# A change to a kernel

A Trainium2 kernel in Tile. Each change is traced through the code before it is run; then its result is given, and at the end why.

## The inputs

From the reference program:

~~~python
D_MODEL = 1024
BATCH = 1
SEQ = 1024
DEPTH = 2
N_META = 16
D_MIX = D_MODEL
ATTN_WIDTH = D_MIX // 2
CONV_CH = D_MIX - ATTN_WIDTH
N_ATTN_HEADS = 4
V_HEAD_DIM = ATTN_WIDTH // N_ATTN_HEADS
HEAD_DIM = V_HEAD_DIM // 2
QK_WIDTH = N_ATTN_HEADS * 2 * HEAD_DIM
IN_WIDTH = 2 * QK_WIDTH + ATTN_WIDTH + 2 * CONV_CH
CONV_WIDTH = 31
D_FF = -(-8 * D_MODEL // (3 * 256)) * 256
ROPE_THETA = 10000.0
Q_BLOCK = 128
NORM_EPS = 1e-5
kernel_name = "hybrid_diffattn_conformer_conv_swiglu"
_drawn_inputs = setup_inputs
def setup_inputs(seed: int = 0) -> dict:
    key = jax.random.key(seed)
    ks = jax.random.split(key, 20)
    f = jnp.float32
    nrm = lambda k, shape, s: jax.random.normal(k, shape, f) * s
    return {
        "x": nrm(ks[0], (BATCH, SEQ, D_MODEL), 1.0),
        "meta_tokens": nrm(ks[1], (N_META, D_MODEL), 1.0),
        "norm1_g": 1.0 + nrm(ks[2], (DEPTH, D_MODEL), 0.02),
        "w_in": nrm(ks[3], (DEPTH, D_MODEL, IN_WIDTH), D_MODEL ** -0.5),
        "b_glu": nrm(ks[4], (DEPTH, 2 * CONV_CH), 0.02),
        "conv_w": nrm(ks[5], (DEPTH, CONV_WIDTH, CONV_CH), CONV_WIDTH ** -0.5),
        "conv_b": nrm(ks[6], (DEPTH, CONV_CH), 0.02),
        "conv_ln_g": 1.0 + nrm(ks[7], (DEPTH, CONV_CH), 0.02),
        "conv_ln_b": nrm(ks[8], (DEPTH, CONV_CH), 0.02),
        "lam_q1": nrm(ks[9], (DEPTH, HEAD_DIM), 0.1),
        "lam_k1": nrm(ks[10], (DEPTH, HEAD_DIM), 0.1),
        "lam_q2": nrm(ks[11], (DEPTH, HEAD_DIM), 0.1),
        "lam_k2": nrm(ks[12], (DEPTH, HEAD_DIM), 0.1),
        "subln_g": 1.0 + nrm(ks[13], (DEPTH, V_HEAD_DIM), 0.02),
        "w_out": nrm(ks[14], (DEPTH, D_MIX, D_MODEL), D_MIX ** -0.5),
        "norm2_g": 1.0 + nrm(ks[15], (DEPTH, D_MODEL), 0.02),
        "w_gate_up": nrm(ks[16], (DEPTH, D_MODEL, 2 * D_FF), D_MODEL ** -0.5),
        "w_down": nrm(ks[17], (DEPTH, D_FF, D_MODEL), D_FF ** -0.5),
        "final_g": 1.0 + nrm(ks[18], (D_MODEL,), 0.02),
    }
def setup_inputs(seed=0):
    import zlib
    import numpy as np
    out = dict(_drawn_inputs(seed))
    spreads = {}
    factors = {'b_glu': 4.189,
     'conv_ln_g': 4.256,
     'conv_ln_b': 4.811,
     'lam_q1': 4.018,
     'subln_g': 3.867,
     'norm2_g': 3.143,
     'final_g': 2.916}
    for name, (base, spread) in spreads.items():
        noise = np.random.default_rng([zlib.crc32(name.encode()), seed]).standard_normal(out[name].shape)
        drawn = base * np.exp(spread * noise) if base else spread * noise
        out[name] = __import__('jax').numpy.asarray(drawn.astype(out[name].dtype))
    for name, factor in factors.items():
        out[name] = (out[name] * factor).astype(out[name].dtype)
    return out
~~~

## The kernel

This version passes the check below.

~~~python
import math
from contextlib import ExitStack
from itertools import chain
import numpy as np
import concourse.bass as bass
import concourse.tile as tile
from concourse import mybir
F32 = mybir.dt.float32
F32R = mybir.dt.float32r
BF16 = mybir.dt.bfloat16
AF = mybir.ActivationFunctionType
ALU = mybir.AluOpType
AX = mybir.AxisListType
P = 128
META = 16
L = 1040
D = 1024
KD = D // P
DEPTH = 2
NH = 4
HD = 64
CCH = 512
CW = 31
DFF = 2816
NF = DFF // P
EPS = 1e-5
GROUPS = ((3, 3, 3, 3, 3, 3, 4), (3, 3, 3, 3, 3, 3, 4))
NQ = 9
KCH = ((0, 400), (400, 912), (912, 1040))
CH0 = ((0, 272), (272, 656), (656, 1040))
CH1 = ((16, 528), (528, 1040))
HALVES = ((0, 528), (528, 1040))
CHF = ((16, 528), (528, 784), (784, 1040))
CHL = ((0, 352), (352, 696), (696, 1040))
SW = 1056
WB = 16
TW = 520
LA = 2
PRODS = ("a11", "s3", "s2", "s1", "a12", "a22", "s4")
OCN = (0, 4, 1, 5, 2, 6, 3, 7)
RA = 2.0
DVEJ = (0, 1)
BGSTEP = 2300.0
AHEAD = 1
CB = 2
SB = 15
PS_BUFS = {"pj": 3, "sc": 3, "tr": 2}
TB = 5
S8 = 8
NS = L // S8
PC = {}
def _cols():
    c = 0
    for l in range(DEPTH):
        for name, n in (("g1", 8), ("g2", 8), ("bglu", 8), ("cb", 4), ("lg", 4), ("lb", 4),
                        ("sub", 1), ("cw", 4 * CW)):
            PC[name, l] = c
            c += n
    PC["fg"] = c
    return c + 8
NPAR = _cols()
def key_chunks(n):
    m = -(-n // 512)
    b = [2 * (j * n // (2 * m)) for j in range(m)] + [n]
    return list(zip(b, b[1:]))
def tok(i):
    return (0, META) if i == 0 else (META + P * (i - 1), META + P * i)
def build(tc, xT, w_in, w_out, w_gu, w_down, params, lams, ctab, consts, tabs, outT):
    nc = tc.nc
    V, S, G, T_ = nc.vector, nc.scalar, nc.gpsimd, nc.tensor
    ctx = ExitStack()
    pool = lambda name, bufs, **kw: ctx.enter_context(tc.tile_pool(name=name, bufs=bufs, **kw))
    cp = pool("cp", 1)
    hp = pool("hp", 1)
    wp = pool("wp", 2)
    sp = pool("sp", 1)
    tp = pool("tp", 1)
    dp = pool("dp", 1, space=bass.MemoryType.DRAM)
    pp = pool("pp", 4, space=bass.MemoryType.PSUM)
    uid = [0]
    def nm(s):
        uid[0] += 1
        return f"{s}{uid[0]}"
    def big(dt=F32):
        return sp.tile([P, SW], dt, tag="S", name=nm("S"), bufs=SB)
    def pair(dt=F32):
        return sp.tile([P, 2, L], dt, tag="ST", name=nm("ST"), bufs=2)
    def ptile():
        return sp.tile([P, L + 4], F32, tag="p", name=nm("p"), bufs=4)
    def accs():
        a, b = pair(), pair()
        return [a[:, 0], a[:, 1], b[:, 0], b[:, 1]] + [ptile()[:, :L] for _ in range(4)]
    def tmp(dt=F32):
        return tp.tile([P, TW], dt, tag="T", name=nm("T"), bufs=TB)
    def slot(dt=F32):
        return wp.tile([P, 4 * P], dt, tag="w", name=nm("w"), bufs=WB)
    phase = []
    def open_phase(name):
        phase.append(ExitStack())
        phase.append(phase[0].enter_context(tc.tile_pool(name=name, bufs=1, reuse_waits="tile")))
    def close_phase():
        phase.pop()
        phase.pop().close()
    def small(n=NQ):
        return tp.tile([P, 16], F32, tag="small", name=nm("s"), bufs=16)
    def ps(tag):
        return pp.tile([P, 512], F32, tag=tag, name=nm(tag), bufs=PS_BUFS[tag])
    par = cp.tile([P, NPAR], F32, name="par")
    con = cp.tile([P, 2 * P + 16], F32, name="con")
    ones = cp.tile([P, P], F32, name="ones")
    onem = cp.tile([P, P], F32, name="onem")
    hh = [hp.tile([P, L], F32R, name=f"hh{k}") for k in range(KD)]
    hl = [hp.tile([P, L], F32R, name=f"hl{k}") for k in range(KD)]
    V.memset(ones, 1.0)
    V.memset(onem, 1.0 / CCH)
    def accum_sq(sqacc, first, src, c0, c1):
        if first:
            S.activation(sqacc[:, c0:c1], src, AF.Square)
        else:
            q = tmp()
            S.activation(q[:, :c1 - c0], src, AF.Square)
            V.tensor_tensor(sqacc[:, c0:c1], sqacc[:, c0:c1], q[:, :c1 - c0], op=ALU.add)
    ident = con[:, 0:P]
    mask = con[:, P:2 * P]
    m16 = con[:, 2 * P:2 * P + 16]
    nc.sync.dma_start(par, params)
    def col(name, l, i=0, n=1):
        c = PC[name, l] if l is not None else PC[name]
        return par[:, c + i:c + i + n]
    def rsqrt_cols(sq, n, blocks=range(NQ)):
        i0, i1 = blocks[0], blocks[-1] + 1
        pst = ps("sc")
        ms = small()
        V.memset(ms, 1.0)
        for i in blocks:
            a, b = tok(i)
            T_.matmul(pst[:b - a, i:i + 1], lhsT=sq[:, a:b], rhs=ones[:, 0:1], start=True, stop=True)
        f0 = max(i0, 1)
        V.tensor_scalar(ms[:, f0:i1], pst[:, f0:i1], 1.0 / n, EPS, op0=ALU.mult, op1=ALU.add)
        if i0 == 0:
            V.tensor_scalar(ms[:META, 0:1], pst[:META, 0:1], 1.0 / n, EPS, op0=ALU.mult, op1=ALU.add)
        rc = small()
        G.tensor_tensor(rc[:, i0:i1], ms[:, i0:i1], mhalf[:, i0:i1], op=ALU.pow)
        return rc
    def spread(rc, blocks=range(NQ), out=None):
        r = big() if out is None else out
        for k0, k1 in KCH:
            bl = [i for i in blocks if k0 <= tok(i)[0] < k1]
            if not bl:
                continue
            pb = ps("sc")
            dg = tmp()
            for i in bl:
                a, b = tok(i)
                n_ = b - a
                V.tensor_scalar(dg[:n_, a - k0:b - k0], ident[:n_, :n_], rc[:n_, i:i + 1], None, op0=ALU.mult)
                T_.matmul(pb[:, a - k0:b - k0], lhsT=ones[:n_, :], rhs=dg[:n_, a - k0:b - k0],
                          start=True, stop=True)
            lo, hi = tok(bl[0])[0], tok(bl[-1])[1]
            S.activation(r[:, lo:hi], pb[:, lo - k0:hi - k0], AF.Copy)
        return r
    mhalf = cp.tile([P, 16], F32, name="mhalf")
    S.activation(mhalf, ones[:, :16], AF.Copy, scale=-0.5)
    def wsplit(src, kn, scale=None, where=None):
        w = []
        for b0 in range(0, kn, 4):
            b1 = min(kn, b0 + 4)
            n = (b1 - b0) * P
            raw = slot()
            rw = raw[:, :n]
            nc.sync.dma_start(rw, src[:, b0:b1, :].rearrange("p k n -> p (k n)"))
            if where is None:
                hi, lo = slot(F32R)[:, :n], slot(F32R)[:, :n]
            else:
                hi, lo = where[:, b0 * P:b1 * P], where[:, (kn + b0) * P:(kn + b1) * P]
            if scale is None:
                S.activation(hi, rw, AF.Copy)
                V.tensor_tensor(lo, rw, hi.bitcast(F32), op=ALU.subtract)
            else:
                S.activation(hi, rw, AF.Copy, scale=scale)
                V.scalar_tensor_tensor(lo, rw, scale, hi.bitcast(F32), op0=ALU.mult, op1=ALU.subtract)
            w += [(hi[:, k * P:(k + 1) * P], lo[:, k * P:(k + 1) * P]) for k in range(b1 - b0)]
        return w
    plan, made = [], {}
    def make_plan(sub_ts):
        for l in range(DEPTH):
            for b in range(20):
                plan.append((("in", l, b), (w_in[l, b], KD), False))
            for n in range(KD):
                plan.append((("oa", l, n), (w_out[l, n, :, 0:4, :], 4, sub_ts[l]), False))
            for n in OCN:
                plan.append((("oc", l, n), (w_out[l, n, :, 4:8, :], 4), False))
            f0 = 0
            for gi, gn in enumerate(GROUPS[l]):
                for n in range(KD):
                    end = l == DEPTH - 1 and gi == len(GROUPS[l]) - 1
                    plan.append((("dn", l, gi, n), (w_down[l, n, :, f0:f0 + gn, :], gn), end and n >= 4))
                f0 += gn
    made_n = [0]
    def make(i):
        while made_n[0] <= i:
            k, args, own = plan[made_n[0]]
            made[k] = wsplit(*args, where=big(F32R) if own else None)
            made_n[0] += 1
    def fetch(*key):
        i = [p[0] for p in plan].index(key)
        make(i)
        j = i + AHEAD
        if j < len(plan) and not (plan[j][0][0] == "dn" and plan[j][0][3] == 0):
            make(j)
        return made.pop(key)
    def prefetch(*key):
        make([p[0] for p in plan].index(key))
    def mm3(out, w, xs, c0, c1):
        n = len(xs)
        for q, (wi, xi) in enumerate(((0, 0), (0, 1), (1, 0))):
            for k in range(n):
                T_.matmul(out, lhsT=w[k][wi], rhs=xs[k][xi][:, c0:c1],
                          start=(q == 0 and k == 0), stop=(q == 2 and k == n - 1))
    def mm3_some(out, w, xs, c0, c1, ks, first, last):
        for k in ks:
            for q, (wi, xi) in enumerate(((0, 0), (0, 1), (1, 0))):
                T_.matmul(out, lhsT=w[k][wi], rhs=xs[k][xi][:, c0:c1],
                          start=(first and q == 0 and k == ks[0]), stop=(last and q == 2 and k == ks[-1]))
    hs = list(zip(hh, hl))
    def split(hi, lo, src):
        S.activation(hi, src, AF.Copy)
        V.tensor_tensor(lo, src, hi.bitcast(F32), op=ALU.subtract)
    def gsplit(hi, lo, src, g):
        S.activation(hi, src, AF.Copy, scale=g)
        V.scalar_tensor_tensor(lo, src, g, hi.bitcast(F32), op0=ALU.mult, op1=ALU.subtract)
    def tt(o, a, b, op):
        V.tensor_tensor(o, a, b, op=op)
    bg, credit = [], [0.0]
    def tick(c):
        credit[0] += c
        while credit[0] >= BGSTEP:
            credit[0] -= BGSTEP
            if bg:
                bg.pop(0)()
    def flush():
        while bg:
            bg.pop(0)()
    def weave(main, filler, ratio):
        tm = tf = 0.0
        for c in main:
            tm += c
            tick(c)
            while tf < tm * ratio:
                x = next(filler, None)
                if x is None:
                    break
                tick(x)
                tf += x
    def drain(*gens):
        for g in gens:
            for c in g:
                tick(c)
    def drain_n(g, n):
        for _ in range(n):
            tick(next(g, 0.0))
    pads, turns = [], [0, 0]
    def make_pads():
        pads[:] = [[phase[1].tile([P, P], F32, tag=f"pad{i}{j}", name=nm("pad")) for j in range(2)]
                   for i in range(2)]
        for t in pads[0] + pads[1]:
            G.memset(t, 0.0)
    def padded(which):
        turns[which] += 1
        return pads[which][turns[which] % 2]
    def project_qk(l, h, cosr, sinr, st, pre=None):
        if pre is None:
            wa = fetch("in", l, 3 * h)
            wb = fetch("in", l, 3 * h + 1)
        else:
            done = []
            for c0, c1 in CH0:
                done.append((ps("pj"), ps("tr")))
            lag = 2
            steps = [(i, k + lag * i) for i in range(2) for k in range(KD)]
            for i, k in sorted(steps, key=lambda t: (t[1], t[0])):
                k -= lag * i
                for q, (x, y) in enumerate(((0, 0), (0, 1), (1, 0))):
                    if True:
                        for c, (c0, c1) in enumerate(CH0):
                            T_.matmul(done[c][i][:, :c1 - c0], lhsT=pre[i][k][x],
                                      rhs=hs[k][y][:, c0:c1], start=(k == 0 and q == 0),
                                      stop=(k == KD - 1 and q == 2))
        st += [pair(F32R) for _ in range(2)]
        if pre is not None:
            ab = [big(), big()]
            for c, (c0, c1) in enumerate(CH0):
                for i in range(2):
                    S.activation(ab[i][:, c0:c1], done[c][i][:, :c1 - c0], AF.Copy)
        for c, (c0, c1) in enumerate(CH0):
            n = c1 - c0
            if pre is None:
                pa, pb = ps("pj"), ps("pj" if h else "tr")
                mm3(pa[:, :n], wa, hs, c0, c1)
            else:
                pa, pb = ab[0][:, c0:c1], ab[1][:, c0:c1]
            t = [tmp() for _ in range(4)]
            tt(t[0][:, :n], pa[:, :n], cosr[:, c0:c1], ALU.mult)
            tt(t[1][:, :n], pa[:, :n], sinr[:, c0:c1], ALU.mult)
            yield 10 * n
            if pre is None:
                mm3(pb[:, :n], wb, hs, c0, c1)
            tt(t[2][:, :n], pb[:, :n], sinr[:, c0:c1], ALU.mult)
            tt(t[3][:, :n], pb[:, :n], cosr[:, c0:c1], ALU.mult)
            tt(t[0][:, :n], t[0][:, :n], t[2][:, :n], ALU.subtract)
            tt(t[1][:, :n], t[1][:, :n], t[3][:, :n], ALU.add)
            for x in range(2):
                split(st[0][:, x, c0:c1], st[1][:, x, c0:c1], t[x][:, :n])
            yield 10 * n
    def make_stacks(st):
        stacks = []
        for c in range(2):
            q = slice(32 * c, 32 * c + 32)
            k = slice(64 + 32 * c, 96 + 32 * c)
            three = []
            for parts in (((0, q), (1, q)), ((0, k), (0, k)), ((1, k), (1, k))):
                s = big(F32R)
                for j, (x, rows) in enumerate(parts):
                    nc.sync.dma_start(s[64 * j:64 * j + 64, :L].bitcast(F32), st[x][rows].bitcast(F32))
                three.append(s)
            stacks.append(three)
        return stacks
    def project_v(l, h, rcol, out):
        wv = fetch("in", l, 3 * h + 2)
        v0 = padded(0)
        vv = big()
        out += [v0, vv]
        def turn(vT, c0, c1):
            s0 = max(c0, META)
            if c0 == 0:
                px = ps("tr")
                T_.transpose(px[:META, :P], vT[:, 0:META], ident)
                S.activation(v0[:META, :], px[:META, :P], AF.Copy, scale=rcol[:META, 0:1])
            px = ps("tr")
            for a in range(s0, c1, P):
                T_.transpose(px[:, a - s0:a - s0 + P], vT[:, a - c0:a - c0 + P], ident)
            for a in range(s0, c1, P):
                i = 1 + (a - META) // P
                S.activation(vv[:, a - META:a - META + P], px[:, a - s0:a - s0 + P], AF.Copy,
                             scale=rcol[:, i:i + 1])
        prev = None
        for c0, c1 in CH0:
            pv = ps("pj")
            mm3(pv[:, :c1 - c0], wv, hs, c0, c1)
            vT = tmp()
            S.activation(vT[:, :c1 - c0], pv[:, :c1 - c0], AF.Copy)
            if prev:
                turn(*prev)
            prev = (vT, c0, c1)
            yield 10 * (c1 - c0) + 300
        turn(*prev)
    def attention(l, h, stacks, v0, vv, nlam, cats, fin):
        q0 = 1 if l == DEPTH - 1 else 0
        oall = big()
        o0 = phase[1].tile([META, P], F32, tag="o0", name=nm("o0"), bufs=2)
        ss = small()
        zz = [small(), small()]
        V.memset(ss, 1.0)
        V.memset(zz[0], 1.0)
        def scores(i):
            qa, qb = tok(i)
            sz = qb - qa
            p = []
            for c in range(2):
                qs, kk, kl = stacks[c]
                pt = ptile()
                nch = 0
                for k0, k1 in key_chunks(qb):
                    n = k1 - k0
                    pc = ps("sc")
                    T_.matmul(pc[:sz, :n], lhsT=qs[:, qa:qb], rhs=kk[:, k0:k1], start=True, stop=False)
                    T_.matmul(pc[:sz, :n], lhsT=qs[:, qa:qb], rhs=kl[:, k0:k1], start=False, stop=True)
                    e = min(k1, qa)
                    if e > k0:
                        V.tensor_scalar(pt[:sz, k0:e], pc[:sz, :e - k0], 1.0, None, op0=ALU.mult, op1=ALU.max,
                                        accum_out=pt[:sz, qb + nch:qb + nch + 1])
                        nch += 1
                V.tensor_tensor(pt[:sz, qa:qb], pc[:sz, qa - k0:n], mask[:sz, :sz], op=ALU.add)
                nmx = small()
                V.tensor_reduce(nmx[:sz, 0:1], pt[:sz, qa:qb + nch], op=ALU.max, axis=AX.X, negate=True)
                S.activation(pt[:sz, :qb], pt[:sz, :qb], AF.Exp, bias=nmx[:sz, 0:1], accum_out=zz[c][:sz, i:i + 1])
                p.append(pt)
            z = small()
            V.reciprocal(z[:sz, 0:1], zz[1][:sz, i:i + 1])
            V.tensor_scalar(z[:sz, 4:5], z[:sz, 0:1], zz[0][:sz, i:i + 1], nlam[:sz], op0=ALU.mult, op1=ALU.mult)
            V.scalar_tensor_tensor(p[0][:sz, :qb], p[1][:sz, :qb], z[:sz, 4:5], p[0][:sz, :qb],
                                   op0=ALU.mult, op1=ALU.add)
            return p[0]
        def turn(i, a):
            qa, qb = tok(i)
            sz = qb - qa
            blocks = []
            gs = [(1, min(4, i + 1))] + [(g, min(g + 4, i + 1)) for g in range(4, i + 1, 4)]
            for g, ge in gs:
                ptg = ps("tr")
                if g == 1:
                    T_.transpose(ptg[:META, 384:384 + sz], a[:sz, 0:META], ident[:sz, :sz])
                    aT0 = padded(1)
                    S.activation(aT0[:META, :sz], ptg[:META, 384:384 + sz], AF.Copy)
                    blocks.append((aT0[:, :sz], v0))
                    if ge <= g:
                        continue
                aT = phase[1].tile([P, 512], F32, tag="aT", name=nm("aT"), bufs=3)
                for j in range(g, ge):
                    ka, kb = tok(j)
                    T_.transpose(ptg[:, (j - g) * P:(j - g + 1) * P], a[:sz, ka:kb], ident[:sz, :sz])
                S.activation(aT[:, :(ge - g) * P], ptg[:, :(ge - g) * P], AF.Copy)
                for j in range(g, ge):
                    blocks.append((aT[:, (j - g) * P:(j - g + 1) * P], vv[:, (j - 1) * P:j * P]))
            return blocks
        def values(i, blocks):
            qa, qb = tok(i)
            sz = qb - qa
            po = ps("tr")
            for j, (lh, rh) in enumerate(blocks):
                T_.matmul(po[:sz, :P], lhsT=lh, rhs=rh, start=(j == 0), stop=(j == len(blocks) - 1))
            dst = o0[:, :] if i == 0 else oall[:, (i - 1) * P:i * P]
            S.activation(dst, po[:sz, :P], AF.Copy)
            S.activation(po[:sz, :P], po[:sz, :P], AF.Square, accum_out=ss[:sz, i:i + 1])
        prev = None
        for i in range(q0, NQ):
            if prev is not None:
                blocks = turn(*prev)
                yield 107 * prev[0] + 107
            a = scores(i)
            yield 4 * tok(i)[1] / 2.4 + 100
            if prev is not None:
                values(prev[0], blocks)
                yield 220 * prev[0] + 220
            prev = (i, a)
        blocks = turn(*prev)
        yield 107 * NQ
        values(prev[0], blocks)
        yield 220 * NQ
        fin.append((q0, ss, zz[0], o0, oall, cats))
    def finalize(q0, ss, z0, o0, oall, cats):
        r0 = small()
        V.reciprocal(r0[:, :NQ], z0[:, :NQ])
        cat = big()
        cats.append(cat)
        f = small()
        tt(f[:, :NQ], r0[:, :NQ], r0[:, :NQ], ALU.mult)
        tt(f[:, :NQ], f[:, :NQ], ss[:, :NQ], ALU.mult)
        V.tensor_scalar(f[:, :NQ], f[:, :NQ], 1.0 / P, EPS, op0=ALU.mult, op1=ALU.add)
        f2 = small()
        G.tensor_tensor(f2[:, :NQ], f[:, :NQ], mhalf[:, :NQ], op=ALU.pow)
        tt(f2[:, :NQ], f2[:, :NQ], r0[:, :NQ], ALU.mult)
        for k0, k1 in KCH:
            pc = ps("tr")
            s0 = k0
            for i in range(q0, NQ):
                a, b = tok(i)
                if a < k0 or a >= k1:
                    continue
                n = b - a
                if i == q0:
                    s0 = a
                src = o0[:, :] if i == 0 else oall[:, (i - 1) * P:i * P]
                V.tensor_scalar(src, src, f2[:n, i:i + 1], None, op0=ALU.mult)
                T_.transpose(pc[:, a - k0:b - k0], src, ident[:n, :n])
            S.activation(cat[:, s0:k1], pc[:, s0 - k0:k1 - k0], AF.Copy)
    def glu(l, j, rs, out):
        z = big()
        ct = None
        if j not in DVEJ:
            ct = phase[1].tile([P, 320], F32, tag="ct", name=nm("ct"), bufs=2)
            nc.sync.dma_start(ct, ctab[l, j])
        out.append((z, ct))
        if j in DVEJ:
            ph = lambda c0, c1: z[:, c0:c1].rearrange("p (n s) -> p n s", s=S8)
        else:
            ph = lambda c0, c1: z[:, :L].rearrange("p (s n) -> p n s", s=S8)[:, c0 // S8:c1 // S8, :]
        ns = lambda t, n: t[:, :n].rearrange("p (n s) -> p n s", s=S8)
        w = fetch("in", l, 12 + 2 * j)
        for c0, c1 in CH0:
            n = c1 - c0
            pa = ps("pj")
            mm3(pa[:, :n], w, hs, c0, c1)
            tt(ph(c0, c1), ns(pa, n), ns(rs[:, c0:c1], n), ALU.mult)
            yield 10 * n
        w = fetch("in", l, 13 + 2 * j)
        for c0, c1 in CH0:
            n = c1 - c0
            pg = ps("pj")
            mm3(pg[:, :n], w, hs, c0, c1)
            t = tmp()
            tt(t[:, :n], pg[:, :n], rs[:, c0:c1], ALU.mult)
            S.activation(t[:, :n], t[:, :n], AF.Sigmoid, bias=col("bglu", l, 4 + j))
            V.scalar_tensor_tensor(ph(c0, c1), ph(c0, c1), col("bglu", l, j), ns(t, n),
                                   op0=ALU.add, op1=ALU.mult)
            yield 10 * n
    def conv_dve(l, j, z, out):
        y = big()
        cw = lambda o: col("cw", l, (CW - 1 - o) * 4 + j)
        bg.append(lambda: V.tensor_scalar(y[:, :L], z[:, :L], cw(0), col("cb", l, j), op0=ALU.mult, op1=ALU.add))
        for o in range(1, CW):
            bg.append(lambda o=o: V.scalar_tensor_tensor(y[:, o:L], z[:, :L - o], cw(o), y[:, o:L],
                                                         op0=ALU.mult, op1=ALU.add))
        bg.append(lambda: S.activation(z[:, :L].rearrange("p (s n) -> p n s", s=S8),
                                       y[:, :L].rearrange("p (n s) -> p n s", s=S8), AF.Copy))
        out[j] = z
    def conv(l, j, z, ct, out):
        xf = big()
        xv = xf.rearrange("p (g n) -> p g n", g=8)
        V.memset(xv[:, :, 0:2], 0.0)
        for g in range(8):
            nc.sync.dma_start(xv[:, g, 2:2 + NS],
                              z[16 * g:16 * g + 16, :L].rearrange("c (s n) -> c s n", s=S8))
        y = big()
        out[j] = y
        py = None
        for g in range(8):
            w = phase[1].tile([P, 5 * P], F32, tag="cw", name=nm("cw"), bufs=CB)
            wv = w[:, :].rearrange("p (d c r) -> p d c r", d=5, c=16)
            a = ct[:, 40 * g:40 * g + 40].rearrange("p (d r) -> p d r", d=5)
            (G if l == 0 and j == 1 else V).tensor_tensor(wv, a.unsqueeze(2).broadcast_to([P, 5, 16, S8]),
                            m16.unsqueeze(1).unsqueeze(3).broadcast_to([P, 5, 16, S8]), op=ALU.mult)
            if g % 3 == 0:
                py = ps("sc")
            o = (g % 3) * NS
            for d in range(5):
                a = 0 if d <= 2 else 2
                T_.matmul(py[:, o + a:o + NS], lhsT=w[:, d * P:(d + 1) * P],
                          rhs=xv[:, g, 2 + a - d:2 + NS - d], start=(d == 0), stop=(d == 4))
            yield 1085
            if g % 3 == 2 or g == 7:
                g0 = g - g % 3
                ysb = tmp()
                S.activation(ysb[:, :o + NS], py[:, :o + NS], AF.Copy)
                for gg in range(g0, g + 1):
                    nc.sync.dma_start(y[16 * gg:16 * gg + 16, :L].rearrange("c (r n) -> c r n", r=S8),
                                      ysb[:, (gg - g0) * NS:(gg - g0 + 1) * NS])
        S.activation(y[:, :L], y[:, :L], AF.Identity, bias=col("cb", l, j))
        yield 0
    def conv_norm(l, ys, cats):
        sq = big()
        for c0, c1 in CHL:
            n = c1 - c0
            pm = ps("sc")
            for j in range(4):
                T_.matmul(pm[:, :n], lhsT=onem, rhs=ys[j][:, c0:c1], start=(j == 0), stop=(j == 3))
            for j in range(4):
                tt(ys[j][:, c0:c1], ys[j][:, c0:c1], pm[:, :n], ALU.subtract)
                accum_sq(sq, j == 0, ys[j][:, c0:c1], c0, c1)
            yield 2400
        rc = rsqrt_cols(sq, CCH)
        yield 3000
        r = spread(rc)
        yield 1500
        for j in range(4):
            tt(ys[j][:, :L], ys[j][:, :L], r[:, :L], ALU.mult)
            c = big()
            S.activation(c[:, :L].rearrange("p (n s) -> p s n", s=S8),
                         ys[j][:, :L].rearrange("p (s n) -> p s n", s=S8), AF.Silu,
                         scale=col("lg", l, j), bias=col("lb", l, j))
            ys[j] = c
            yield 2000
        for j in range(4):
            hi, lo = big(F32R), big(F32R)
            split(hi[:, :L], lo[:, :L], ys[j][:, :L])
            cats.append((hi, lo))
        yield 0
    nlams, subs = [], []
    def small_params(l):
        lam_init = 0.8 - 0.6 * math.exp(-0.3 * l)
        lt = tmp()
        nc.sync.dma_start(lt[:, :4 * HD], lams[l])
        lq = lt[:, :4 * HD].rearrange("p (a b d) -> p a b d", a=2, b=2)
        le = small()
        tt(lq[:, :, 0, :], lq[:, :, 0, :], lq[:, :, 1, :], ALU.mult)
        V.tensor_reduce(le[:, 0:2], lq[:, :, 0, :], op=ALU.add, axis=AX.X)
        S.activation(le[:, 2:4], le[:, 0:2], AF.Exp)
        nlam_t = nlams[l]
        V.scalar_tensor_tensor(nlam_t, le[:, 3:4], -lam_init, le[:, 2:3], op0=ALU.add, op1=ALU.subtract)
        sub_t = subs[l]
        V.tensor_scalar(sub_t, col("sub", l), 1.0 - lam_init, None, op0=ALU.mult)
    xraw = big()
    nc.sync.dma_start(xraw[:, :L], xT[0])
    for l in range(DEPTH):
        nlams.append(cp.tile([P, 1], F32, name=nm("nlam")))
        subs.append(cp.tile([P, 1], F32, name=nm("subs")))
    make_plan(subs)
    for l in range(DEPTH):
        open_phase(f"mix{l}")
        make_pads()
        last = l == DEPTH - 1
        chunks = CH1 if last else CH0
        if l == 0:
            hsrc = [xT[n] for n in range(KD)]
            hsave = [dp.tile([P, L], F32, name=f"hs{n}") for n in range(KD)]
        else:
            hsrc = hsave
        pre = None
        if l == 0:
            raws = []
            pre = []
            sqacc = big()
            for k in range(KD):
                if k in (0, 2):
                    pre.append(fetch("in", 0, k // 2))
                raw = big() if k else xraw
                raws.append(raw)
                if k:
                    nc.sync.dma_start(raw[:, :L], xT[k])
                gsplit(hh[k], hl[k], raw[:, :L], col("g1", 0, k))
                for c0, c1 in HALVES:
                    t = raw[:, c0:c1]
                    S.activation(sqacc[:, c0:c1] if k == 0 else t, t, AF.Square)
                    if k:
                        tt(sqacc[:, c0:c1], sqacc[:, c0:c1], t, ALU.add)
            nc.sync.dma_start(con, consts)
        rcol = rsqrt_cols(sqacc, D)
        rs = spread(rcol)
        cosr, sinr = big(), big()
        for t, i in ((cosr, 0), (sinr, 1)):
            nc.sync.dma_start(t[:, :L], tabs[i])
        for c0, c1 in CH0:
            for t in (cosr, sinr):
                tt(t[:, c0:c1], t[:, c0:c1], rs[:, c0:c1], ALU.mult)
        acats, ccats, ys, zs = [], [], [None] * 4, []
        def wout_attn(n):
            w = fetch("oa", l, n)
            t = acc[n]
            for c0, c1 in chunks:
                po = ps("pj")
                mm3(po[:, :c1 - c0], w, acats, c0, c1)
                tt(t[:, c0:c1], po[:, :c1 - c0], t[:, c0:c1], ALU.add)
                yield 5 * (c1 - c0)
        def glus(js):
            for j in js:
                yield from glu(l, j, rs, zs)
                if j in DVEJ:
                    conv_dve(l, j, zs[j][0], ys)
        st, vs = [], []
        drain(project_qk(l, 0, cosr, sinr, st, pre))
        if l == 0:
            for i in range(DEPTH):
                small_params(i)
        cats, fin = [], []
        for h in range(NH):
            stacks = make_stacks(st)
            vs = []
            drain(project_v(l, h, rcol, vs))
            if fin:
                finalize(*fin.pop())
            st = []
            if h + 2 == NH:
                fill, ratio = chain(project_qk(l, h + 1, cosr, sinr, st), glus((0,))), RA
            elif h + 1 < NH:
                fill, ratio = project_qk(l, h + 1, cosr, sinr, st), 1.3
            else:
                fill, ratio = glus((1, 2)), 1.8
            weave(attention(l, h, stacks, *vs, nlams[l], cats, fin), fill, ratio)
            drain(fill)
        fill = glus((3,))
        drain_n(fill, 2)
        finalize(*fin.pop())
        weave(conv(l, 2, *zs[2], ys), fill, 2.4)
        drain(fill)
        for cat in cats:
            hi, lo = big(F32R), big(F32R)
            a = chunks[0][0]
            split(hi[:, a:L], lo[:, a:L], cat[:, a:L])
            acats.append((hi, lo))
        acc = accs()
        for n in range(KD):
            nc.sync.dma_start(acc[n][:, chunks[0][0]:], hsrc[n][:, chunks[0][0]:])
        fill = chain(wout_attn(0), wout_attn(1))
        weave(conv(l, 3, *zs[3], ys), fill, 1.6)
        drain(fill)
        flush()
        fill = chain(*[wout_attn(n) for n in range(2, KD)])
        weave(conv_norm(l, ys, ccats), fill, 1.0)
        drain(fill)
        t0 = chunks[0][0]
        H = (L - t0) // 2
        half = ((t0, t0 + H), (t0 + H, L))
        sub = ((0, H),) if H <= 512 else ((0, H // 2), (H // 2, H))
        sqacc = big()
        homes = hh + hl
        xc = {q: [None] * 4 for q in PRODS}
        def forms(k):
            (a0, a1), (b0, b1) = half
            x, y = acc[k], acc[k + 4]
            g, e = col("g2", l, k), col("g2", l, k + 4)
            stt = lambda o, a, sc, b, op: V.scalar_tensor_tensor(o, a, sc, b, op0=ALU.mult, op1=op)
            src = {"a11": (x[:, a0:a1], g), "a12": (y[:, a0:a1], e)}
            def new(q, sc=None):
                t = tmp()[:, :H]
                src[q] = (t, sc)
                return t
            def hi(q):
                t = homes.pop(0) if homes else big(F32R)
                xc[q][k] = (t[:, 0:H], t[:, TW:TW + H])
                a, sc = src[q]
                S.activation(xc[q][k][0], a, AF.Copy, **({} if sc is None else {"scale": sc}))
            def lo(q):
                h, t = xc[q][k]
                a, sc = src[q]
                if sc is None:
                    tt(t, a, h.bitcast(F32), ALU.subtract)
                else:
                    stt(t, a, sc, h.bitcast(F32), ALU.subtract)
            hi("a11")
            d = new("s1", g)
            tt(d, x[:, b0:b1], x[:, a0:a1], ALU.subtract)
            hi("s1")
            lo("a11")
            yield
            lo("s1")
            yield "second"
            s4 = new("s4")
            S.activation(s4, y[:, b0:b1], AF.Copy, scale=e)
            s3 = new("s3")
            stt(s3, x[:, b0:b1], g, s4, ALU.subtract)
            hi("s3")
            s2 = new("s2")
            stt(s2, d, g, s4, ALU.subtract)
            hi("s2")
            lo("s3")
            yield
            hi("a12")
            s1 = new("a22")
            stt(s1, y[:, a0:a1], e, s2, ALU.add)
            lo("s2")
            yield
            hi("a22")
            hi("s4")
            lo("a12")
            yield
            lo("a22")
            lo("s4")
            yield
        def squares(n):
            for c0, c1 in half:
                accum_sq(sqacc, n == 0, acc[n][:, c0:c1], c0, c1)
                yield
        raws, made7 = {}, {}
        def load7(j):
            raws[j] = []
            for t, h in ((0, 0), (1, 0), (1, 1), (0, 1)):
                r = slot()
                nc.sync.dma_start(r, w_gu[l, j, t, :, 4 * h:4 * h + 4, :].rearrange("p k n -> p (k n)"))
                raws[j].append(r)
        def hilo(j, q, src):
            hi, lo = slot(F32R), slot(F32R)
            split(hi, lo, src)
            made7[j, q] = (hi, lo)
        def prep(j, q):
            if j not in raws:
                load7(j)
            r = raws[j]
            g1, u1, u2, g2 = r[:4]
            if q == "a11":
                hilo(j, q, g1)
            elif q == "s3":
                x = slot()
                tt(x, u1, g1, ALU.subtract)
                hilo(j, q, x)
            elif q == "s2":
                x, y = slot(), slot()
                tt(x, u1, u2, ALU.add)
                tt(y, g1, x, ALU.subtract)
                r += [x, y]
                hilo(j, q, y)
            elif q == "a12":
                hilo(j, q, g2)
            elif q == "s1":
                hilo(j, q, r[4])
            elif q == "a22":
                hilo(j, q, u2)
            else:
                x = slot()
                tt(x, g2, r[5], ALU.add)
                hilo(j, q, x)
                del raws[j]
        steps = [(j, q) for j in range(NF) for q in PRODS]
        nprep = [0]
        def ahead(i):
            while nprep[0] < min(len(steps), i + 1):
                j, q = steps[nprep[0]]
                prep(j, q)
                if q == "s1" and j + 1 < NF:
                    load7(j + 1)
                nprep[0] += 1
        def product(outs, j, q, first):
            w = made7.pop((j, q))
            for c, (s0, s1) in enumerate(sub):
                for p, (wi, xi) in enumerate(((0, 0), (0, 1), (1, 0))):
                    for k in range(4):
                        T_.matmul(outs[c][:, :s1 - s0], lhsT=w[wi][:, k * P:(k + 1) * P],
                                  rhs=xc[q][k][xi][:, s0:s1], start=(first and p == 0 and k == 0),
                                  stop=(p == 2 and k == 3), skip_group_check=True)
        todo, first, second = [], [], []
        def some(n, form=True):
            while n and (todo or (form and (first or second))):
                q = (second or first or todo) if form else todo
                x = next(q[0], 0)
                if x == 0:
                    q.pop(0)
                    continue
                if x == "second":
                    halves.append(q.pop(0))
                n -= 1
        halves = []
        no = 0
        for i, n in enumerate(OCN):
            w = fetch("oc", l, n)
            t = acc[n]
            for c0, c1 in chunks:
                po = ps(("pj", "tr")[no % 2])
                no += 1
                mm3(po[:, :c1 - c0], w, ccats, c0, c1)
                tt(t[:, c0:c1], po[:, :c1 - c0], t[:, c0:c1], ALU.add)
                some(1)
            if i == 4:
                ahead(1)
            if i % 2:
                while not halves:
                    some(1)
                second.append(halves.pop())
                todo += [squares(n - 4), squares(n)]
            else:
                first.append(forms(n))
        while second:
            some(1)
        ahead(2)
        close_phase()
        open_phase(f"ffn{l}")
        sb = [ps("sc") for _ in sub]
        for c, (s0, s1) in enumerate(sub):
            T_.matmul(sb[c][:, :s1 - s0], lhsT=xc["a11"][0][0][:, :P], rhs=xc["a11"][0][0][:, s0:s1],
                      start=True, stop=True)
        jobs, later, sq = [], [], [None]
        nd = [0]
        def down(gi, f0, gn, mids):
            end = gi == len(GROUPS[l]) - 1
            ws = {}
            if end:
                sq[0] = big()
            if end and last:
                order = [(n, [c]) for c in CHF for n in range(KD)]
                rf = big()
            else:
                order = [(n, chunks) for n in range(KD)]
            def settle(n, c0, c1, po):
                t = acc[n]
                tt(t[:, c0:c1], po[:, :c1 - c0], t[:, c0:c1], ALU.add)
                if end:
                    if not last:
                        gsplit(hh[n][:, c0:c1], hl[n][:, c0:c1], t[:, c0:c1], col("g1", l + 1, n))
                    accum_sq(sq[0], n == 0, t[:, c0:c1], c0, c1)
            outs = [(n, c) for n, cs in order for c in cs]
            owed = []
            def close(c):
                c0, c1 = c
                bl = range(1 + (c0 - META) // P, 1 + (c1 - META) // P)
                spread(rsqrt_cols(sq[0], D, bl), bl, rf)
                for m in range(KD):
                    t = acc[m]
                    V.scalar_tensor_tensor(t[:, c0:c1], t[:, c0:c1], col("fg", None, m), rf[:, c0:c1],
                                           op0=ALU.mult, op1=ALU.mult)
                    nc.sync.dma_start(outT[m, :, c0 - META:c1 - META], t[:, c0:c1])
            early = 4 if end else 0
            pos = []
            for n, (c0, c1) in outs[:early]:
                if n not in ws:
                    ws[n] = fetch("dn", l, gi, n)
                po = ps(("pj", "tr")[len(pos) % 2])
                pos.append(po)
                mm3_some(po[:, :c1 - c0], ws[n], mids, c0, c1, range(gn - 1), True, False)
            for (n, (c0, c1)), po in zip(outs, pos):
                mm3_some(po[:, :c1 - c0], ws[n], mids, c0, c1, [gn - 1], False, True)
                settle(n, c0, c1, po)
            for i, (n, (c0, c1)) in enumerate(outs):
                if i >= early:
                    if n not in ws:
                        ws[n] = fetch("dn", l, gi, n)
                    po = ps(("pj", "sc")[nd[0] % 2])
                    nd[0] += 1
                    mm3(po[:, :c1 - c0], ws[n], mids, c0, c1)
                    settle(n, c0, c1, po)
                if end and not last and c1 == L:
                    nc.sync.dma_start(hsave[n], acc[n])
                if end and last:
                    if owed and n == 2:
                        close(owed.pop())
                    if n == KD - 1:
                        owed.append((c0, c1))
            for c in owed:
                close(c)
        f0 = gi = 0
        mids = []
        i = 0
        for j in range(NF):
            gn = GROUPS[l][gi]
            m = len(mids)
            mh, ml = (big(F32R), big(F32R)) if m == 0 else (None, None) if m == 3 else [
                phase[1].tile([P, L], F32R, tag="m", name=nm("m"), bufs=4) for _ in range(2)]
            for q in PRODS:
                ahead(i + LA)
                if q == "a11":
                    sa = [ps("pj") for _ in sub]
                    product(sa, j, q, True)
                    for c, (s0, s1) in enumerate(sub):
                        S.activation(sb[c][:, :s1 - s0], sa[c][:, :s1 - s0], AF.Copy)
                elif q == "s3":
                    sd = [ps("tr") for _ in sub]
                    product(sd, j, q, True)
                    v1 = tmp()
                    for c, (s0, s1) in enumerate(sub):
                        S.activation(v1[:, s0:s1], sd[c][:, :s1 - s0], AF.Copy)
                elif q == "s2":
                    product(sb, j, q, False)
                    v0 = tmp()
                    for c, (s0, s1) in enumerate(sub):
                        S.activation(v0[:, s0:s1], sb[c][:, :s1 - s0], AF.Copy)
                elif q == "a12":
                    product(sa, j, q, False)
                    if j == 0:
                        rs = spread(rc, range(1 if last else 0, NQ))
                    z0 = tmp()[:, :H]
                    for c, (s0, s1) in enumerate(sub):
                        tt(z0[:, s0:s1], sa[c][:, :s1 - s0], rs[:, half[0][0] + s0:half[0][0] + s1], ALU.mult)
                    S.activation(z0, z0, AF.Silu)
                elif q == "s1":
                    product(sb, j, q, False)
                    for c, (s0, s1) in enumerate(sub):
                        tt(v1[:, s0:s1], sb[c][:, :s1 - s0], v1[:, s0:s1], ALU.add)
                elif q == "a22":
                    product(sd, j, q, False)
                    tt(z0, z0, rs[:, half[0][0]:half[0][1]], ALU.mult)
                    for c, (s0, s1) in enumerate(sub):
                        tt(v0[:, s0:s1], sd[c][:, :s1 - s0], v0[:, s0:s1], ALU.add)
                    tt(z0, z0, v0[:, :H], ALU.mult)
                else:
                    product(sb, j, q, False)
                    z1 = tmp()[:, :H]
                    for c, (s0, s1) in enumerate(sub):
                        tt(z1[:, s0:s1], sb[c][:, :s1 - s0], rs[:, half[1][0] + s0:half[1][0] + s1], ALU.mult)
                    S.activation(z1, z1, AF.Silu)
                    if m == 3:
                        mh, ml = big(F32R), big(F32R)
                    split(mh[:, half[0][0]:half[0][1]], ml[:, half[0][0]:half[0][1]], z0)
                if q == "a11":
                    for f in later:
                        f()
                    later.clear()
                    if jobs:
                        prefetch("dn", l, jobs[0][0], 0)
                if j == 0:
                    some(6)
                    if q == "s1":
                        some(99)
                        rc = rsqrt_cols(sqacc, D, range(1 if last else 0, NQ))
                if j == NF - 1 and q == "s1":
                    prefetch("dn", l, len(GROUPS[l]) - 1, 0)
                if q == "s3":
                    for job in jobs:
                        down(*job)
                    jobs.clear()
                i += 1
            def finish(z1=z1, v1=v1, mh=mh, ml=ml):
                h0, h1 = half[1]
                tt(z1, z1, rs[:, h0:h1], ALU.mult)
                tt(z1, z1, v1[:, :H], ALU.mult)
                split(mh[:, h0:h1], ml[:, h0:h1], z1)
            later.append(finish)
            mids.append((mh, ml))
            if len(mids) == gn:
                jobs.append((gi, f0, gn, mids))
                f0 += gn
                gi += 1
                mids = []
        for f in later:
            f()
        for job in jobs:
            down(*job)
        sqacc = sq[0]
        close_phase()
    ctx.close()
def _layout(i):
    f = np.float32
    c = np.ascontiguousarray
    a = {k: np.asarray(v) for k, v in i.items()}
    x = np.concatenate([a["meta_tokens"], a["x"][0]], axis=0)
    out = {"xT": c(x.T.reshape(KD, P, L))}
    blk = lambda w: w.reshape(w.shape[0], -1, P, w.shape[2])
    wi = a["w_in"]
    cols = []
    for h in range(NH):
        for half in range(2):
            for base in (0, 512):
                for cc in range(2):
                    s = base + (h * 2 + cc) * HD + 32 * half
                    cols.append(np.arange(s, s + 32))
        cols.append(np.arange(1024 + h * P, 1024 + (h + 1) * P))
    for j in range(4):
        cols.append(np.arange(1536 + j * P, 1536 + (j + 1) * P))
        cols.append(np.arange(2048 + j * P, 2048 + (j + 1) * P))
    wi = wi[:, :, np.concatenate(cols)]
    nb = lambda w: c(blk(w).reshape(DEPTH, -1, P, w.shape[2] // P, P).transpose(0, 3, 2, 1, 4))
    out["w_in"] = nb(wi)
    out["w_out"] = nb(a["w_out"])
    gu = nb(a["w_gate_up"])
    out["w_gu"] = c(gu.reshape(DEPTH, 2, NF, P, KD, P).transpose(0, 2, 1, 3, 4, 5))
    out["w_down"] = nb(a["w_down"])
    par = np.zeros((P, NPAR), f)
    put = lambda name, l, v: par.__setitem__((slice(None), slice(PC[name, l], PC[name, l] + v.shape[1])), v)
    pk = lambda v: v.reshape(-1, P).T
    lams = []
    for l in range(DEPTH):
        put("g1", l, pk(a["norm1_g"][l]))
        put("g2", l, pk(a["norm2_g"][l]))
        put("bglu", l, pk(a["b_glu"][l]))
        put("cb", l, pk(a["conv_b"][l]))
        put("lg", l, pk(a["conv_ln_g"][l]))
        put("lb", l, pk(a["conv_ln_b"][l]))
        put("sub", l, pk(a["subln_g"][l]))
        put("cw", l, pk(a["conv_w"][l].reshape(-1)))
        lam = np.concatenate([a["lam_q1"][l], a["lam_k1"][l], a["lam_q2"][l], a["lam_k2"][l]])
        lams.append(np.broadcast_to(lam, (P, 4 * HD)))
    par[:, PC["fg"]:PC["fg"] + 8] = pk(a["final_g"])
    out["params"] = par
    out["lams"] = c(np.stack(lams))
    ct = np.zeros((DEPTH, 4, 16, S8, 8, 5, S8), f)
    cw = a["conv_w"].reshape(DEPTH, CW, 4, 8, 16)
    for s in range(S8):
        for d in range(5):
            for r in range(S8):
                off = S8 * d + r - s
                if 0 <= off < CW:
                    ct[:, :, :, s, :, d, r] = cw[:, CW - 1 - off].transpose(0, 1, 3, 2)
    out["ctab"] = ct.reshape(DEPTH, 4, P, 320)
    con = np.zeros((P, 2 * P + 16), f)
    con[:, :P] = np.eye(P, dtype=f)
    con[:, P:2 * P] = np.where(np.arange(P)[None, :] <= np.arange(P)[:, None], 0.0, -1e30)
    con[np.arange(P), 2 * P + np.arange(P) // S8] = 1.0
    out["consts"] = con
    pos = np.arange(L, dtype=f)
    inv = (10000.0 ** (-np.arange(0, HD, 2, dtype=f) / f(HD))).astype(f)
    ang = (pos[None, :] * inv[:, None]).astype(f)
    tab = np.stack([np.cos(ang.astype(np.float64)), np.sin(ang.astype(np.float64))])
    tab = np.tile(tab, (1, 4, 1))
    tab[:, :64] *= HD ** -0.5
    out["tabs"] = tab.astype(f)
    return out
_ORDER = ("xT", "w_in", "w_out", "w_gu", "w_down", "params", "lams", "ctab", "consts", "tabs")
def kernel(**inputs):
    import concourse.bacc as _bacc
    from concourse.bass_utils import run_bass_kernel_spmd as _run
    lay = _layout(inputs)
    nc = _bacc.Bacc("TRN2", target_bir_lowering=False, num_devices=1, dynamic_dma_scratch_size=1024)
    arrays, args = {}, []
    for name in _ORDER:
        arr = np.ascontiguousarray(lay[name])
        arrays[f"in_{name}"] = arr
        args.append(nc.dram_tensor(f"in_{name}", arr.shape, mybir.dt.from_np(arr.dtype), kind="ExternalInput").ap())
    args.append(nc.dram_tensor("out_T", (KD, P, L - META), F32, kind="ExternalOutput").ap())
    with tile.TileContext(nc) as tc:
        build(tc, *args)
    r = _run(nc, [arrays], core_ids=[0])
    got = np.asarray(r.results[0]["out_T"])
    return np.ascontiguousarray(got.reshape(D, L - META).T)[None]
~~~

## The check

Each version is built for the chip and then run in the instruction-level simulator with its race detector on. The run must end, and the outputs must be finite and agree with the reference within bounds. A version can fail by a data race, a semaphore race, a deadlock, NaN or inf, wrong values, a read of memory that it has not written, or a refusal by the build. The simulator fills memory that was never written with NaN and refuses most reads of bytes that still belong to an earlier tile. Tile gives a tile its slot at its first write; tiles of one tag take their slots in the order in which the code first writes them, while other ready work may be reordered; a deadlock over slots is found when the kernel is built.

## Change 1, to the kernel above

~~~diff
--- before.py
+++ after.py
@@ -561,8 +561,8 @@
             ys[j] = c
             yield 2000
         for j in range(4):
-            hi, lo = big(F32R), big(F32R)
-            split(hi[:, :L], lo[:, :L], ys[j][:, :L])
+            hi, lo = (hl[2 * j], hl[2 * j + 1]) if j < 3 else (big(F32R)[:, :L], big(F32R)[:, :L])
+            split(hi, lo, ys[j][:, :L])
             cats.append((hi, lo))
         yield 0
     nlams, subs = [], []
@@ -623,11 +623,13 @@
             for t in (cosr, sinr):
                 tt(t[:, c0:c1], t[:, c0:c1], rs[:, c0:c1], ALU.mult)
         acats, ccats, ys, zs = [], [], [None] * 4, []
+        no = [0]
         def wout_attn(n):
             w = fetch("oa", l, n)
             t = acc[n]
             for c0, c1 in chunks:
-                po = ps("pj")
+                po = ps(("pj", "tr")[no[0] % 2])
+                no[0] += 1
                 mm3(po[:, :c1 - c0], w, acats, c0, c1)
                 tt(t[:, c0:c1], po[:, :c1 - c0], t[:, c0:c1], ALU.add)
                 yield 5 * (c1 - c0)
@@ -682,7 +684,7 @@
         half = ((t0, t0 + H), (t0 + H, L))
         sub = ((0, H),) if H <= 512 else ((0, H // 2), (H // 2, H))
         sqacc = big()
-        homes = hh + hl
+        homes = hh + [None] * 12 + hl[6:] + hl[:6]
         xc = {q: [None] * 4 for q in PRODS}
         def forms(k):
             (a0, a1), (b0, b1) = half
@@ -695,7 +697,7 @@
                 src[q] = (t, sc)
                 return t
             def hi(q):
-                t = homes.pop(0) if homes else big(F32R)
+                t = homes.pop(0) or big(F32R)
                 xc[q][k] = (t[:, 0:H], t[:, TW:TW + H])
                 a, sc = src[q]
                 S.activation(xc[q][k][0], a, AF.Copy, **({} if sc is None else {"scale": sc}))
@@ -709,10 +711,7 @@
             hi("a11")
             d = new("s1", g)
             tt(d, x[:, b0:b1], x[:, a0:a1], ALU.subtract)
-            hi("s1")
             lo("a11")
-            yield
-            lo("s1")
             yield "second"
             s4 = new("s4")
             S.activation(s4, y[:, b0:b1], AF.Copy, scale=e)
@@ -724,10 +723,12 @@
             hi("s2")
             lo("s3")
             yield
-            hi("a12")
+            hi("s1")
             s1 = new("a22")
             stt(s1, y[:, a0:a1], e, s2, ALU.add)
             lo("s2")
+            hi("a12")
+            lo("s1")
             yield
             hi("a22")
             hi("s4")
@@ -808,16 +809,32 @@
                     halves.append(q.pop(0))
                 n -= 1
         halves = []
-        no = 0
+        row = lambda: ps(("pj", "tr")[no[0] % 2])
+        outs = [(n, c0, c1) for n in OCN for c0, c1 in chunks]
+        ws, opened = {}, []
+        def rows_of(n):
+            if n not in ws:
+                ws[n] = fetch("oc", l, n)
+            return ws[n]
+        for n, c0, c1 in outs[:4]:
+            opened.append(row())
+            no[0] += 1
+        for k in range(4):
+            for po, (n, c0, c1) in zip(opened, outs):
+                mm3_some(po[:, :c1 - c0], rows_of(n), ccats, c0, c1, [k], k == 0, k == 3)
         for i, n in enumerate(OCN):
-            w = fetch("oc", l, n)
+            w = rows_of(n)
             t = acc[n]
             for c0, c1 in chunks:
-                po = ps(("pj", "tr")[no % 2])
-                no += 1
-                mm3(po[:, :c1 - c0], w, ccats, c0, c1)
+                if opened:
+                    po = opened.pop(0)
+                else:
+                    po = row()
+                    no[0] += 1
+                    mm3(po[:, :c1 - c0], w, ccats, c0, c1)
                 tt(t[:, c0:c1], po[:, :c1 - c0], t[:, c0:c1], ALU.add)
                 some(1)
+            del ws[n]
             if i == 4:
                 ahead(1)
             if i % 2:
~~~

### Trace

1. The diff, hunk by hunk.
- `conv_norm`: `ccats` pairs for j = 0..2 move from tag "S" to `hl[0]`..`hl[5]`. Pair 3 stays on "S".
- `wout_attn`: PSUM rows alternate "pj"/"tr" through the counter `no[0]`.
- `homes`: becomes 8 `hh`, 12 None, `hl[6:]`, `hl[:6]`. `hi` pops and falls back on `big`.
- `forms`: `hi("s1")` and `lo("s1")` move into the third piece after the start, one bare yield goes, and `hi("a12")` moves later.
- Output projection: four rows are opened together, k outermost, with weights kept in `ws`.

2. `hl` as `ccats`. Does anything still need the old contents of `hl`? Its readers are the `hs` uses in `project_qk`, `project_v` and `glu`. The last one is `fill = glus((3,))`, finished by `drain(fill)` after `conv(l, 2, ...)`, ahead of `conv_norm`. Each tile is [P, 1040] F32R and `split(hi, lo, ys[j][:, :L])` writes all 1040 columns, so the reads at `[:, c0:c1]` up to 1040 find written bytes. `hi.bitcast(F32)` on a whole `hl` tile resembles the bitcast of `hh[k]` in `gsplit`. Pair 3 is `big(F32R)[:, :L]`, of the same width.

3. Number of pops. Each `forms` calls `hi` for a11, s3, s2, s1, a12, a22, s4, which makes 7. Four k values give 28. The list has 8+12+2+6 = 28 entries, so `homes.pop(0)` never meets an empty list. A None yields `big`; a tile object is expected to be truthy (its class is not printed).

4. Does a form overwrite `hl[0..5]` while a later output matmul still needs `ccats`? Tile would keep program order, so such a write would be silently wrong. Indices 22..27 are the dangerous ones. Pops per piece: start 1 (a11), P2 two, P3 two (s1, a12), P4 two, P5 none.
Layer 0 has three `some(1)` calls per n.
- i=0: nothing is queued.
- i=1: f0 start (1 pop); `halves` holds it, and it is then moved to `second`.
- i=2: P2, P3, P4 (7).
- i=3: P5, then f1 start (8), then a squares step.
- i=4: up to 14. i=5: 15. i=6: 21.
- i=7: P5 of f2, then f3 start, the 22nd pop, index 21 = `hl[7]`, then squares.
f3 enters `second` only after n=7's last chunk, so indices 22..27 come in `while second: some(1)`, after every `mm3` on `ccats`.

5. Layer 1 has two calls per n.
- i=1: 1 pop. i=2: 5. i=3: P4 (7) and P5, then `while not halves` starts f1 (8).
- i=4: 12. i=5: 14, then f2 start (15). i=6: 19. i=7: 21, then f3 start takes index 21 = `hl[7]` after both chunks.
The remaining six again follow all matmuls. The overwrite suspicion does not hold in either layer.

6. Slots of "S", 15 in all. While the last output matmul is pending, live are pair 3 of `ccats` (2), the 12 None homes, and `sqacc` (1, first written at i=3 in layer 0). That is 15 exactly. Is another alive? `acats` is last read by `wout_attn`, drained already; the Silu outputs `c` end at their `split`; `r`, `rs`, `z` and `vv` are finished. `own` bigs belong only to the last group's "dn". In layer 1 squares do not run in this loop at all, so `sqacc` takes its slot later. The sum fits with no cycle.
In the FFN: 12 homes, `rs`, `mh`, `ml` = 15. `sqacc` is finished by `rsqrt_cols` at s1, before `rs` at a12. The next group's m == 0 pair is first written at s4, after `down` at s3. The home count on "S" was 28-16 = 12 before too.

7. "T" slots, 5. The longer life of `d` matters here. At the first write of `s1 = new("a22")` live are d, s4, s2 and the new one, since s3 ended with `lo("s3")` in P2. Even counting s3 that is five. Can the next form's `d` be alive as well? `first` is stepped only when `second` is empty, which follows P5. Squares beside a waiting `d` need one more slot. No wait points to a later release.

8. Data order in `forms`. `hi("s1")` reads `d`, which no line modifies; `stt(s2, d, g, s4, ...)` only reads it. `lo("s1")` follows `hi("s1")`, and `lo("a12")` in P4 follows `hi("a12")` in P3. The start uses only x = `acc[k]`; y = `acc[k+4]` enters after i odd has settled it. Each form's columns are 0:H and 520:520+H, at most 1040.

9. Opened rows. `no[0]` reaches 24 in layer 0 and 16 in layer 1, both even, so the four rows are pj, tr, pj, tr: 2 of 3 and 2 of 2. Each is its own [P, 512] fp32 bank, with width at most 512. `mm3_some` with ks=[k] gives start only at k=0, q=0 and stop only at k=3, q=2. The Trainium skill's PSUM page says a first matmul clears bits only in its own 2 KiB bank, so four interleaved groups leave each other alone. All 12 products per row are present.

10. Consumption. `outs[:4]` is (0,three chunks),(4,first) in layer 0 and (0,two),(4,two) in layer 1; the main loop visits the same order and pops from `opened`. The fifth row is "pj", where a third slot is free; the next "tr" waits for the `tt` of row 1, which is earlier in the code. `rows_of` fetches each n once and `del ws[n]` follows its use.

11. "w" slots, 16. During the opening, oc 0, 4 and the made-ahead oc 1 hold 6, with raws passing through. At `ahead(1)` (i=4) the live weights are those of the old loop: n=2 and n=6. `load7` adds 4 raws plus the splits, as before.

12. "tr" in `wout_attn`. It runs beside `conv` and `conv_norm`, which use "sc"; `finalize`, a "tr" user, came earlier. Names: `down` has its own `outs` and `ws`; `product` takes `outs` as a parameter. `no` remains the one list per layer.

13. End of layer 0: `gsplit(hh[n], hl[n], ...)` in the last `down` comes after all products of j=21, so `hl[:6]` as homes is read out by then.

14. Weighing. The riskiest new access is the form write into `hl[0..5]` beside `ccats`; it is closed by the pop count, 22 at most, before `second.append(halves.pop())` for i=7. Next comes the exact fill of 15 "S" slots, which closes. The forecast is a pass, the remaining doubt being the truth value of a tile and an uncounted live "S" tile.

Verdict before the run: it passes the check (chance of passing: 88 in 100).

### Result

The version passed the check. It also gave the right result on a Trainium2 chip.

## Why change 1 passed

A near version deadlocked:

~~~text
DeadlockException: Deadlock detected!
Tile S965_4936 (needed by I-4938, InstTensorTensor from kernel.py::231) is waiting for a slot of tag 'S' of pool 'sp' (bufs=15); all of that tag's slots are held by S867_4393, S868_4394, S869_4397, S870_4398, S871_4401, S872_4402, S873_4405, S874_4406, S956_4894, S958_4911, S960_4927, S961_4928, S962_4931, S963_4932, S964_4935.
Tile tr986_5065 (needed by I-5066, InstMatmult from kernel.py::221) is waiting for a slot of tag 'tr' of pool 'pp' (bufs=2); all of that tag's slots are held by tr975_4992, tr977_4994.
[cut]
~~~

From that version to this one (the hunks that bear on the fault; 4 others are left out):

~~~diff
--- before.py
+++ after.py
@@ -187,10 +187,7 @@
             for b in range(20):
                 plan.append((("in", l, b), (w_in[l, b], KD), False))
-            oa = lambda n: plan.append((("oa", l, n), (w_out[l, n, :, 0:4, :], 4, sub_ts[l]), False))
-            for n in range(KD - 1):
-                oa(n)
+            for n in range(KD):
+                plan.append((("oa", l, n), (w_out[l, n, :, 0:4, :], 4, sub_ts[l]), False))
             for n in OCN:
-                if n == KD - 1:
-                    oa(n)
                 plan.append((("oc", l, n), (w_out[l, n, :, 4:8, :], 4), False))
             f0 = 0
@@ -565,6 +562,6 @@
             yield 2000
         for j in range(4):
-            hi, lo = big(F32R), big(F32R)
-            split(hi[:, :L], lo[:, :L], ys[j][:, :L])
+            hi, lo = (hl[2 * j], hl[2 * j + 1]) if j < 3 else (big(F32R)[:, :L], big(F32R)[:, :L])
+            split(hi, lo, ys[j][:, :L])
             cats.append((hi, lo))
         yield 0
@@ -680,5 +677,5 @@
         drain(fill)
         flush()
-        fill = chain(*[wout_attn(n) for n in range(2, KD - 1)])
+        fill = chain(*[wout_attn(n) for n in range(2, KD)])
         weave(conv_norm(l, ys, ccats), fill, 1.0)
         drain(fill)
@@ -816,17 +812,14 @@
         row = lambda: ps(("pj", "tr")[no[0] % 2])
         outs = [(n, c0, c1) for n in OCN for c0, c1 in chunks]
-        ws, open_ = {}, []
+        ws, opened = {}, []
         def rows_of(n):
             if n not in ws:
-                if n == KD - 1:
-                    ws[n] = fetch("oa", l, n) + fetch("oc", l, n)
-                else:
-                    ws[n] = fetch("oc", l, n)
+                ws[n] = fetch("oc", l, n)
             return ws[n]
         for n, c0, c1 in outs[:4]:
-            open_.append(row())
+            opened.append(row())
             no[0] += 1
         for k in range(4):
-            for po, (n, c0, c1) in zip(open_, outs):
+            for po, (n, c0, c1) in zip(opened, outs):
                 mm3_some(po[:, :c1 - c0], rows_of(n), ccats, c0, c1, [k], k == 0, k == 3)
         for i, n in enumerate(OCN):
@@ -834,10 +827,10 @@
             t = acc[n]
             for c0, c1 in chunks:
-                if open_:
-                    po = open_.pop(0)
+                if opened:
+                    po = opened.pop(0)
                 else:
                     po = row()
                     no[0] += 1
-                    mm3(po[:, :c1 - c0], w, ccats if n < KD - 1 else acats + ccats, c0, c1)
+                    mm3(po[:, :c1 - c0], w, ccats, c0, c1)
                 tt(t[:, c0:c1], po[:, :c1 - c0], t[:, c0:c1], ALU.add)
                 some(1)
~~~

The near version stuck on tag "S" (15 slots) while `conv_norm` splits its outputs.

In the near version row 7 used `acats + ccats` in one `mm3`. Its q-major order reads `acats` again after `ccats`, so all eight `acats` tiles stay live until at least the `hi` tile of every `ccats` pair is written. The message fits this. S867 to S874 are eight tiles, likely `acats`. S956 and S958 are likely the Silu outputs of j = 2 and 3. S960 to S964 are five tiles of the first three pairs. 8 + 2 + 5 = 15, and S965, wanted by an InstTensorTensor, is likely the third `lo`. The message is cut, and the "tr" wait is likely a follow-on.

Here `wout_attn(n) for n in range(2, KD)` reads `acats` without `ccats`, so those matmuls can finish and free the slots, even those coded after the splits. Independently, `(hl[2 * j], hl[2 * j + 1]) if j < 3` leaves one pair on "S": at most 8 + 4 Silu outputs + 2 = 14.

The loan of `hl` holds because at most 22 homes are popped before the last `ccats` matmul (22 in layer 0, 21 in layer 1); `hl[:6]` are entries 23 to 28. The rule, slots given at first write in code order, comes from the stated check; the cycle comes from code and message. This version also ran correctly on the chip.

The trace in hindsight. The forecast was right. Steps 3 to 6 decided it: 28 entries, 22 pops in both layers, and 2 + 12 + 1 = 15 recount correctly.

Step 1 is false: `hi("s1")` does not go "into the third piece after the start"; it goes into the second piece after it, which step 4 calls P3.

Step 6 calls `acats` "drained already", true only for the output loop. The peak in `conv_norm`, where the near version stuck, was never counted. Its FFN sum also leaves out the pair that `if m == 3:` adds. Step 3's tile truth value rested on a guess; the pass settles it, and the doubt over an uncounted "S" tile.

To carry over. When a change moves matmuls that read one set of pooled tiles into a group that also reads a later set of the same tag, count both sets plus the sources still being split at the moment the later set is written. When tiles are lent out as homes, count the pops made before their last reader.
